# A change to a kernel

A Trainium2 kernel in Tile. Each change is traced through the code before it is run; then its result is given, and at the end why.

## The inputs

From the reference program:

~~~python
D_MODEL = 1024
BATCH = 1
SEQ = 2048
DEPTH = 2
DEC_BATCH = 8
DEC_SEQ = 4
PAST_LEN = 2048
PAGE_SIZE = 128
N_EVEN = (DEPTH + 1) // 2
N_ODD = DEPTH // 2
A_HEADS = 4
A_HEAD_DIM = D_MODEL // 8
A_WIDTH = A_HEADS * A_HEAD_DIM
B_HEADS = 4
B_HEAD_DIM = D_MODEL // 8
B_WIDTH = B_HEADS * B_HEAD_DIM
C_HEADS = 4
C_KEY_WIDTH = D_MODEL // 2
C_VAL_WIDTH = D_MODEL
C_KEY_DIM = C_KEY_WIDTH // C_HEADS
C_VAL_DIM = C_VAL_WIDTH // C_HEADS
C_GATE_RANK = 16
GLA_GATE_NORMALIZER = 16.0
CHUNK = 64
Q_BLOCK = 128
EVEN_IN = 4 * A_WIDTH + 4 * B_WIDTH + B_HEADS
ODD_IN = 2 * C_KEY_WIDTH + 2 * C_VAL_WIDTH + C_GATE_RANK
EPS = 1e-6
kernel_name = 'hgrn2_fox_gla_hybrid_step'
_drawn_inputs = setup_inputs
def setup_inputs(seed: int = 0) -> dict:
    key = jax.random.key(seed)
    ks = jax.random.split(key, 24)
    n_pages = PAST_LEN // PAGE_SIZE
    n_used = DEC_BATCH * n_pages
    n_pool = n_used + (n_used + 3) // 4
    nrm = jax.random.normal
    page_table = jax.random.permutation(ks[0], n_pool)[:n_used].reshape(DEC_BATCH, n_pages).astype(jnp.int32)
    return {
        'x_prompt': nrm(ks[1], (BATCH, SEQ, D_MODEL), jnp.float32),
        'x_sample': nrm(ks[2], (DEC_BATCH, DEC_SEQ, D_MODEL), jnp.float32),
        'cache_fox_k': nrm(ks[3], (N_EVEN, n_pool, PAGE_SIZE, B_HEADS, B_HEAD_DIM), jnp.float32),
        'cache_fox_v': nrm(ks[4], (N_EVEN, n_pool, PAGE_SIZE, B_HEADS, B_HEAD_DIM), jnp.float32),
        'cache_fox_logf': jax.nn.log_sigmoid(8.0 + 0.5 * nrm(ks[5], (N_EVEN, n_pool, PAGE_SIZE, B_HEADS), jnp.float32)),
        'state_hgrn': 0.5 * nrm(ks[6], (N_EVEN, DEC_BATCH, A_HEADS, A_HEAD_DIM, A_HEAD_DIM), jnp.float32),
        'state_gla': nrm(ks[7], (N_ODD, DEC_BATCH, C_HEADS, C_KEY_DIM, C_VAL_DIM), jnp.float32),
        'page_table': page_table,
        'norm_even': 1.0 + 0.1 * nrm(ks[8], (N_EVEN, D_MODEL), jnp.float32),
        'w_in_even': nrm(ks[9], (N_EVEN, D_MODEL, EVEN_IN), jnp.float32) * D_MODEL ** -0.5,
        'b_fox_f': 4.0 + 0.5 * nrm(ks[10], (N_EVEN, B_HEADS), jnp.float32),
        'lb_logits': 0.5 * nrm(ks[11], (N_EVEN + 1, A_WIDTH), jnp.float32),
        'hgrn_gain': 1.0 + 0.1 * nrm(ks[12], (N_EVEN, A_WIDTH), jnp.float32),
        'w_out_even': nrm(ks[13], (N_EVEN, A_WIDTH + B_WIDTH, D_MODEL), jnp.float32) * (A_WIDTH + B_WIDTH) ** -0.5,
        'norm_odd': 1.0 + 0.1 * nrm(ks[14], (N_ODD, D_MODEL), jnp.float32),
        'w_in_odd': nrm(ks[15], (N_ODD, D_MODEL, ODD_IN), jnp.float32) * D_MODEL ** -0.5,
        'w_gla_gate': nrm(ks[16], (N_ODD, C_GATE_RANK, C_KEY_WIDTH), jnp.float32) * C_GATE_RANK ** -0.5,
        'b_gla_gate': 0.1 * nrm(ks[17], (N_ODD, C_KEY_WIDTH), jnp.float32),
        'gla_gain': 1.0 + 0.1 * nrm(ks[18], (N_ODD, C_VAL_WIDTH), jnp.float32),
        'w_out_odd': nrm(ks[19], (N_ODD, C_VAL_WIDTH, D_MODEL), jnp.float32) * C_VAL_WIDTH ** -0.5,
        'final_norm': 1.0 + 0.1 * nrm(ks[20], (D_MODEL,), jnp.float32),
    }
def setup_inputs(seed=0):
    import zlib
    import numpy as np
    out = dict(_drawn_inputs(seed))
    spreads = {}
    factors = {'cache_fox_k': 3.876, 'cache_fox_v': 3.029, 'cache_fox_logf': 59.444}
    for name, (base, spread) in spreads.items():
        noise = np.random.default_rng([zlib.crc32(name.encode()), seed]).standard_normal(out[name].shape)
        drawn = base * np.exp(spread * noise) if base else spread * noise
        out[name] = __import__('jax').numpy.asarray(drawn.astype(out[name].dtype))
    for name, factor in factors.items():
        out[name] = (out[name] * factor).astype(out[name].dtype)
    return out
~~~

## The kernel

This version passes the check below. Parts that the changes do not touch are left out, as marked.

~~~python
from contextlib import ExitStack
import concourse.bass as bass
import concourse.tile as tile
from concourse import mybir
from concourse._compat import with_exitstack
from concourse.masks import make_identity
F32 = mybir.dt.float32
F32R = mybir.dt.float32r
BF16 = mybir.dt.bfloat16
I32 = mybir.dt.int32
I8 = mybir.dt.int8
AF = mybir.ActivationFunctionType
# ... lines 13 to 15 left out
P = 128
D = 1024
KT = D // P
T = 2048
HALF = 1024
DB, DS = 8, 4
TS = DB * DS
NTOK = T + TS
NPG = 16
NH = 4
EPS = 1e-6
WU = 272
LAG_N = 1
ASK = 1
# ... lines 30 to 38 stand in the diff
LIN3_A = 30000.0
# ... lines 40 to 46 stand in the diff
SCALE = 128.0 ** -0.5
LEVELS = (1, 2, 4, 8, 16, 32, 64)
def as32(ap):
    return ap.bitcast(F32)
# ... lines 51 to 65 left out
    for _ in g:
        pass
class Parts(tuple):
    def __new__(cls, both):
        self = super().__new__(cls, (both[:, 0], both[:, 1]))
        self.both = both
        return self
class Kern:
# ... lines 74 to 76 left out
        self.loaded = {}
    def consts(self):
        nc, i = self.nc, self.i
        cp = self.ctx.enter_context(self.tc.tile_pool(name="const", bufs=1))
# ... lines 81 to 86 left out
        self.ident = cp.tile([P, P], F32, name="ident")
# ... lines 88 to 193 left out
        t = pool.tile(shape, F32, tag="rs_t", name=f"rst_{nm}")
        nc.vector.tensor_scalar(t, ss, 1.0 / n, EPS, ALU.mult, ALU.add)
        r = pool.tile(shape, F32, tag="rs_r", name=f"rsr_{nm}")
        nc.gpsimd.tensor_tensor(r, t, self.mhalf[: shape[0]].to_broadcast(shape), ALU.pow)
        return r
    def norm_groups(self, pool, pps, act, hf, get_tile, gain, tags=("gr", "o")):
        nc = self.nc
        tiles = self.ttiles(hf)
        def mk(grp):
            xs = []
            def prep():
                for c0, n in grp:
                    xt = get_tile(c0, n)
                    sq = pool.tile([P, D], BF16, tag="th", name=f"nsq{c0}")
                    ss = pool.tile([P, 1], F32, tag="nss", name=f"nss{c0}")
# ... lines 209 to 212 left out
            def turn():
                c0 = grp[0][0]
                if grp[-1][0] == HALF:
                    self.sam = None
                for k in range(KT):
                    ps = pps.tile([P, 512], F32, tag=tags[k % 2], name=f"nt{c0}_{k}")
                    w = 0
                    for (_, n), xn in zip(grp, xs):
                        nc.tensor.transpose(ps[:, w : w + n], xn[:n, k * P : (k + 1) * P], self.ident[:n, :n])
                        w += n
                    self.split_evac(ps[:, :w], act[0][:, k, c0 : c0 + w], act[1][:, k, c0 : c0 + w],
                                    gain[:, k : k + 1])
# ... lines 225 to 227 left out
    def handover(groups, first, last=iter(())):
        for t in range(len(groups) + 3):
# ... lines 230 to 237 left out
            if t >= 3:
                c = next(first, None)
# ... lines 240 to 242 left out
        yield from first
    def split_evac(self, ps, hi, lo, scale):
        nc = self.nc
        self.last_a = nc.scalar.activation(hi, ps, AF.Copy, scale=scale)
        self.last_v = nc.vector.scalar_tensor_tensor(lo, ps, scale, as32(hi), ALU.mult, ALU.subtract)
    def load_unit(self, pool, w, cols, nm, first=None):
# ... lines 249 to 275 stand in the diff
        nc.tensor.matmul(ps, lh[0], rh[0], start=first, stop=False)
        nc.tensor.matmul(ps, lh[0], rh[1], start=False, stop=False)
        nc.tensor.matmul(ps, lh[1], rh[0], start=False, stop=last)
    def proj_fm(self, pps, act, W, off, M, hf, evac, nm):
        for c0, n in self.segs(hf):
            ps = pps.tile([P, 512], F32, tag="pj", name=f"pf_{nm}{c0}")
            for k in range(KT):
                self.mm3(ps[:M, :n], [x[:, k, off : off + M] for x in W],
# ... lines 284 to 286 left out
    def proj_tm(self, pps, act, W, hf, evac, nm, width=256, pairs=True):
        tl = self.ttiles(hf)
        per = 2 if width == 256 and pairs else 1
        for g in range(0, len(tl), per):
            grp = tl[g : g + per]
# ... lines 292 to 296 left out
            ps = pps.tile([P, per, width], F32, tag="pj", name=f"pt_{nm}{g}")
# ... lines 298 to 303 left out
    def few_rows(self, pps, act, W, c0, nm):
        nc = self.nc
        if self.sam is None:
            self.sam = self.few.tile([P, KT, 2, TS], F32R, tag="sam", name=f"sam_{nm}")
            for j, x in enumerate(act):
                nc.vector.tensor_copy(self.sam[:, :, j], as32(x[:, :, c0 : c0 + TS]))
        ps = pps.tile([P, 2, 256], F32, tag="pj", name=f"pS_{nm}")
# ... lines 311 to 313 left out
        t = self.few.tile([P, 512], F32, tag="c2", name=f"few_{nm}")[:TS, :256].unsqueeze(1)
# ... lines 315 to 318 left out
    def silu2(self, wp, dst, ps, n, nm):
        nc = self.nc
        th = wp.tile([P, 512], F32, tag="th", name=f"th_{nm}")
        nc.scalar.activation(th[:, :n], ps, AF.Tanh, scale=0.5)
        nc.vector.scalar_tensor_tensor(dst, th[:, :n], 1.0, ps, ALU.add, ALU.mult)
    def lin_attn(self, wp, pps, hf, h, dv, q, f, k, v, vs, sg, gain, S, s0, s_out, p_out, ydst, nm):
# ... lines 325 to 327 left out
        sc, scs = self.scT[h % 2], self.scTs[h % 2]
        def pair_sums(x, y, w, tag):
            pd = wp.tile([P, 512], F32, tag="pd", name=f"pd_{nm}{tag}")
# ... lines 331 to 350 left out
        cpb = 512 // dv
        late = []
        def finish(po, g, rows, ncol, cnt):
            ss = wp.tile([P, cpb], F32, tag="ss", name=f"ss_{nm}{g}")
            on = wp.tile([P, cpb, dv], F32, tag="c2", name=f"on_{nm}{g}")
# ... lines 356 to 360 left out
            def out(c0, dcol):
                for t in range(nt):
# ... lines 363 to 368 left out
                    for x in range(2 if g == "S" else 1):
                        yo, src, gate = y[:, :w], py[:, :w], sg[t][:, c0 : c0 + w]
                        if g == "S":
                            src = bass.AP(py.tensor, py.offset + 16 * x, [py.ap[0], [36, 4], [1, DS]])
# ... lines 373 to 377 left out
        def levels(ws):
            for w in ws:
# ... lines 380 to 386 left out
                else:
                    span = max(2 * w, 32)
                    M, N = span - w, span // 2
# ... lines 390 to 395 left out
                    for r in range(0, P, span):
                        src = ps[r : r + M]
# ... lines 398 to 405 left out
                if hf == 0 and w <= 2:
                    ps = pps.tile([P, 4, 64], F32, tag="gr", name=f"gls_{nm}{w}")
                    rhs = q[:, HALF:n].rearrange("p (b two j) -> p b two j", two=2, j=w)[:, :, 1]
                    nc.tensor.matmul(ps[:TS, 0, : TS // 2], k[:, HALF:n], rhs, start=True, stop=True)
                    dst = scs.rearrange("p g (b two j) -> p g b two j", two=2, j=w)[:, :, :, 1]
                    mask = self.mlev[w][:TS, : TS // 2].rearrange("p (b j) -> p b j", j=w)
                    src = ps[:TS, 0, : TS // 2].rearrange("p (b j) -> p b j", j=w)
                    sh = [TS, 4, TS // 2 // w, w]
                    nc.vector.copy_predicated(dst, mask.unsqueeze(1).to_broadcast(sh), src.unsqueeze(1).to_broadcast(sh))
# ... lines 415 to 417 left out
                kv = k[:, :m].rearrange("p (b two j) -> p b two j", two=2, j=w)
                fv = f[:, :m].rearrange("p (b two j) -> p b two j", two=2, j=w)
                t0, t1 = fv[:, :, 0, w - 1 : w], fv[:, :, 1, w - 1 : w]
                nc.vector.tensor_tensor(xv[:, :, 1], xv[:, :, 1], t0.to_broadcast([P, nb, w]), ALU.mult)
# ... lines 422 to 435 stand in the diff
                nc.vector.tensor_tensor(k3[64:], pk[64:r3, 0], as32(k3[64:]), ALU.subtract)
                nc.scalar.activation(v3[:TS], vs, AF.Copy)
                nc.scalar.activation(v3[64:], vs, AF.Copy)
                nc.vector.tensor_tensor(v3[TS:64], vs, as32(v3[:TS]), ALU.subtract)
                ksrc = as32(k3)
            else:
                r3, v3 = TS, vs
                nc.tensor.transpose(pk[:TS, 0], k[:, HALF:n], self.ident)
                ksrc = pk[:TS, 0]
            kpad = [wp.tile([r3, 4, P], F32R if dv == 256 else F32, tag="kt", name=f"kpad_{nm}{j}") for j in range(2)]
            for j in range(2):
                nc.vector.tensor_tensor(kpad[j], ksrc.unsqueeze(1).to_broadcast([r3, 4, P]),
                                        self.rowmask[:r3, 4 * j : 4 * j + 4].unsqueeze(2).to_broadcast([r3, 4, P]),
                                        ALU.mult)
            po = pps.tile([P, cpb, dv], F32, tag="o", name=f"oS_{nm}")
            nc.tensor.matmul(po[:, 0], scs.rearrange("p g t -> p (g t)"), vs, start=True, stop=False)
            yield 300
            dec = f[:, HALF:n].rearrange("p (b t) -> p b t", t=DS)[:, :, DS - 1]
            for half in range(2):
# ... lines 455 to 464 left out
                yield 2.4 * dv
                for x, sb in enumerate(sbs):
                    b0 = 4 * half + x * cpb
                    st = pps.tile([P, cpb, dv], F32, tag="st", name=f"stS_{nm}{b0}")
                    for j in range(cpb):
                        nc.tensor.matmul(st[:, j], kpad[half][:, (b0 + j) % 4], v3, start=True, stop=True)
                    yield 213 * cpb
                    nc.gpsimd.tensor_tensor(sb, sb, dec[:, b0 : b0 + cpb].unsqueeze(2).to_broadcast([P, cpb, dv]),
                                            ALU.mult)
                    nc.vector.tensor_tensor(sb, sb, st, ALU.add)
                    nc.sync.dma_start(s_out[b0 : b0 + cpb].rearrange("b k v -> k b v"), sb)
            fn = finish(po, "S", P, dv, 1)
            yield 440
            fn(HALF, T)
        yield from levels(LEVELS[:2])
        if hf == 0:
# ... lines 481 to 516 stand in the diff
            if len(late) > 1:
                fn, a, b = late.pop(0)
# ... lines 519 to 525 stand in the diff
    def even_half(self, hf, act, wpool, wp, pps, npool, S):
        nc, i, o = self.nc, self.i, self.o
        w = i["w_in_even"][0]
        n = self.ncols(hf)
        sg, v, vs, q, f, k = {}, {}, {}, {}, {}, {}
        def c4(nm):
            return wp.tile([P, HALF + TS], F32, tag="c4", name=nm)
        def unit(cols, nm, run):
            return (lambda first=None: self.load_unit(wpool, w, cols, nm + str(hf), first), run)
        U = {}
        def mk_v(hp):
            def run(W):
                for h in (2 * hp, 2 * hp + 1):
                    v[h] = wp.tile([P, 8, P], F32, tag="v4", name=f"v{hf}{h}")
                    vs[h] = wp.tile([TS, P], F32, tag="vs", name=f"vs{hf}{h}")
                def ev(ps, g, cnt, m):
                    for j, h in enumerate((2 * hp, 2 * hp + 1)):
                        src = ps[:, :, j * P : (j + 1) * P]
# ... lines 544 to 549 left out
        def mk_g(hp):
            def run(W):
                for j in range(2):
                    h = 2 * hp + j
                    sg[h] = wp.tile([P, HALF + TS], F32, tag="sg", name=f"sg{hf}{h}")
# ... lines 555 to 582 left out
                        t = wp.tile([P, 512], F32, tag="c2", name=f"B{which}{hf}{h}{c0}")
# ... lines 584 to 591 left out
        def mk_bkv(hp, which):
            wide = which == "v" and hp == 0
            width = 260 if wide else 256
            def run(W):
                cs = slice(hp * 256, hp * 256 + 256)
                held = []
                def ev(ps, g, cnt, m):
# ... lines 599 to 602 left out
                        held[:] = [wp.tile([P, 2, 256], F32, tag="c2", name=f"B{which}{hf}{hp}{g}")]
# ... lines 604 to 620 left out
                    if which == "k":
                        pk = pps.tile([P, 2, 256], F32, tag="gr", name=f"BkT{hf}{hp}{g}")
# ... lines 623 to 627 left out
                        ks = wp.tile([P, 2, 256], F32, tag="c2", name=f"BkS{hf}{hp}{g}")
# ... lines 629 to 645 left out
        def lin(h):
            return self.lin_attn(wp, pps, hf, h, P, q[h], f[h], k[h], v[h], vs[h], [sg[h]],
                                 self.g_hgrn[:, h : h + 1], S[h], i["state_hgrn"][0, :, h],
                                 o["hgrn_s"][0, :, h], o["hgrn_p"][0, 0, h], [self.yT[0][h]], f"A{hf}{h}")
        return U, lin
    def phase_even(self):
        tc, nc, i = self.tc, self.nc, self.i
        def pool(name, **kw):
# ... lines 654 to 665 stand in the diff
            for hf in range(2):
                def get_x(c0, m, hf=hf):
                    t = wp.tile([P, HALF + TS], F32, tag="c4", name=f"nx{hf}_{c0}")[:, :D]
                    src = i["x_prompt"][0, hf * HALF + c0 : hf * HALF + c0 + m] if c0 < HALF else \
                        i["x_sample"].rearrange("b t d -> (b t) d")
                    self.last_x = nc.sync.dma_start(t[:m], src)
                    return t
                U, lin = self.even_half(hf, act, wpool, wp, pps, nrm, S)
                order = ["v0", "g0", "qf0", "qf1", "Bq0", "Bg0", "v1", "g1", "qf2", "qf3", "Bq1", "Bg1",
                         "Bk0", "Bv0", "Bk1", "Bv1"]
                us = [U[x] for x in order]
                groups = self.norm_groups(nrm, pps, act, hf, get_x, self.g_even)
                first = self.handover(groups, self.dense(us, 0, 1), last)
# ... lines 679 to 685 stand in the diff
                        self.more_consts(wp)
                else:
                    next(first)
                    self.loaded[us[0][0]] = us[0][0]()
                drain(first)
                cost = 20800.0
                drain(self.dense(us, 1, 3))
                drain(mux(lin(0), LIN_E[hf], self.dense(us, 3, 5), 2 * cost))
                drain(mux(lin(1), LIN_E[hf], self.dense(us, 5, 8), 3 * cost))
                drain(self.dense(us, 8, 9))
                drain(mux(lin(2), LIN_E[hf], self.dense(us, 9, 11), 2 * cost))
                drain(mux(lin(3), LIN_E[hf], self.dense(us, 11, 14), 3 * cost))
                drain(self.dense(us, 14, 15))
                last = self.dense(us, 15, 16)
            drain(last)
    def dense(self, us, a, b):
        def ask(x):
            if x < len(us) and us[x][0] not in self.loaded:
                self.loaded[us[x][0]] = us[x][0]()
# ... lines 705 to 730 left out
    def phase_fox(self):
        tc, nc, o = self.tc, self.nc, self.o
        with tc.tile_pool(name="fe", bufs=2, reuse_waits="tile") as f1, \
                tc.tile_pool(name="fx", bufs=2, reuse_waits="tile") as f0, \
                tc.tile_pool(name="fpa", bufs=2, space=PSUM, reuse_waits="tile") as pp1, \
                tc.tile_pool(name="fpb", bufs=2, space=PSUM, reuse_waits="tile") as pp0:
            fx = Pool(f0, {"vh": 5, "vl": 5, "P": 17, "th": 3, "tl": 3, "sg": 2, "y": 1},
# ... lines 738 to 746 left out
            with tc.tile_pool(name="fs", bufs=1, side="right", reuse_waits="tile") as s0:
# ... lines 748 to 751 left out
                prompt = self.fox_prompt(fx, pps, ntri, caus)
                drain(mux(prompt, FOX_P, self.fox_sample(fs, pps), FOX_S))
    def load_split(self, fx, src, nm, tag):
        nc = self.nc
        r = fx.tile([P, 512], F32, tag="raw", name=f"raw_{nm}")
        if len(src.shape) == 3:
            nc.sync.dma_start(r.rearrange("p (c d) -> p c d", d=src.shape[2]), src)
        else:
            nc.sync.dma_start(r, src)
        hi = fx.tile([P, 512], F32R, tag=tag + "h", name=f"h_{nm}")
        lo = fx.tile([P, 512], F32R, tag=tag + "l", name=f"l_{nm}")
        nc.scalar.activation(hi, r, AF.Copy)
        nc.gpsimd.tensor_tensor(lo, r, as32(hi), ALU.subtract)
        return hi, lo
# ... lines 766 to 771 stand in the diff
                cbs[h] = fx.tile([P, T], F32, tag="cb", name=f"cb{h}")
            cb = cbs[h]
            pc = pps.tile([P, 4, P], F32, tag="t", name=f"pc{h}{g}")
            for c in range(4):
# ... lines 776 to 784 left out
        def loads(h, G):
            gs = slice(G * 512, (G + 1) * 512)
            Q[h, G] = self.load_split(fx, self.qTd[h][:, gs], f"q{h}{G}", "q")
# ... lines 788 to 791 left out
            SG[h, G] = fx.tile([P, 512], F32, tag="sg", name=f"fsg{h}{G}")
            nc.sync.dma_start(SG[h, G], self.sgd[h][:, gs])
        def scores(h, G, b):
# ... lines 795 to 801 left out
            for j in range(G + 1):
# ... lines 803 to 805 left out
                lt = fx.tile([P, 512], F32, tag="P", name=f"L{h}{tb}{j}")
                L.append((lt, w))
                parts = [(0, 512, cb[:, j * 512 : j * 512 + 512])] if j < G else \
                    ([(0, b * P, cb[:, j * 512 : j * 512 + b * P])] if b else []) + [(b * P, (b + 1) * P, cm)]
                for a, e, bs in parts:
# ... lines 811 to 815 left out
            nm = fx.tile([P, 8], F32, tag="st1", name=f"nm{h}{tb}")
# ... lines 817 to 819 left out
            if G:
                nc.vector.reduce_sum(nm[:, 1:2], nm[:, 2 : 3 + G], axis=mybir.AxisListType.X)
                nc.vector.reciprocal(nm[:, 1:2], nm[:, 1:2])
            else:
                nc.vector.reciprocal(nm[:, 1:2], nm[:, 2:3])
            for lt, w in L:
# ... lines 826 to 857 stand in the diff
        groups = [(h, G) for h in range(NH) for G in range(4)]
        loads(0, 0)
        pv, ns = iter(()), 0
        for j, (h, G) in enumerate(groups):
            rows = []
            for b in range(4):
                rows.append((yield from scores(h, G, b)))
                if b == 0 and j + 1 < len(groups):
                    loads(*groups[j + 1])
                for _ in range(ns // 4):
# ... lines 868 to 871 left out
            po = pps.tile([P, 512], F32, tag="o", name=f"fo{h}{G}")
            if j + 1 < len(groups):
                pv, ns = values(h, G, rows, po, 0, 4), 4 * (G + 1)
        yield from values(h, G, rows, po, 0, 2)
        yield from values(h, G, rows, po, 2, 4)
    def fox_sample(self, fs, pps):
# ... lines 878 to 880 left out
        def one(shape, name, dt=F32):
# ... lines 882 to 885 left out
        def page(cache, b, j):
            b0, nb = (0, DB) if cache == "cache_fox_k" else (b // 4 * 4, 4)
# ... lines 888 to 894 left out
            if cache == "cache_fox_k":
                first, step = j % 4 == 0, 1
            else:
                first, step = b == b0, 4
# ... lines 899 to 938 left out
        psf = pps.tile([P, NH, P], F32, tag="sc", name="psf")
        for h in range(NH):
            pt = pps.tile([P, 512], F32, tag="kt", name=f"lfT{h}")
            nc.tensor.transpose(pt[:, :P], lfp[:, :, h], self.ident)
            lt = fs.tile([P, 512], F32, tag="kt", name=f"lfTs{h}")
# ... lines 944 to 964 left out
        def turn(n):
            c, b, h = n // (DB * NH), n // NH % DB, n % NH
            if h == 0:
                pages[c, b] = [page("cache_fox_k", b, 4 * c + j) for j in range(4)]
            pgs = pages[c, b]
            pk = pps.tile([P, 512], F32, tag="kt", name=f"pkt{c}{b}{h}")
            for j in range(4):
                nc.tensor.transpose(pk[:, j * P : (j + 1) * P], pgs[j][:, h * P : (h + 1) * P], self.ident)
            kt = fs.tile([P, 512], F32, tag="kt", name=f"kts{c}{b}{h}")
            if n % 3 == 0:
                nc.scalar.activation(kt, pk, AF.Copy)
            else:
                nc.vector.tensor_copy(kt, pk)
            return kt
        LAG = 2
        kts = {}
        total = 4 * DB * NH
        sc = None
# ... lines 983 to 990 left out
                sc = pps.tile([P, 512], F32, tag="sc", name=f"sc{c}")
# ... lines 992 to 1004 left out
        sc = pps.tile([P, 512], F32, tag="sc", name="scn")
# ... lines 1006 to 1018 left out
        for g in range(4):
            pt = pps.tile([P, 4, NH, DB, DS], F32, tag="kt", name=f"ppt{g}")
# ... lines 1021 to 1027 left out
        pt = pps.tile([P, 4, NH, DB, DS], F32, tag="kt", name="pptn")
# ... lines 1029 to 1031 left out
        oS = fs.tile([P, 512], F32, tag="kt", name="oS")
        nc.gpsimd.memset(oS, 0.0)
        for g in range(2):
            pv = pps.tile([P, 512], F32, tag="sc", name=f"pv{g}")
# ... lines 1036 to 1047 left out
            pt = pps.tile([P, NH, 4, 32], F32, tag="kt", name=f"oT{g}")
            for h in range(NH):
                nc.tensor.transpose(pt[:, h].rearrange("p b r -> p (b r)"), oS[:, h * P : (h + 1) * P], self.ident)
            for h in range(NH):
                nc.vector.tensor_tensor(ys[:, h, 4 * g : 4 * g + 4], pt[:, h, :, 4 * h : 4 * h + 4],
                                        sgs[:, h, 16 * g : 16 * g + 16].rearrange("p (b t) -> p b t", t=DS), ALU.mult)
            yield 440
# ... lines 1055 to 1063 stand in the diff
                w = min(256, m - s)
                hi, lo = (x[:, :, c0 + s : c0 + s + w] for x in act)
# ... lines 1066 to 1074 stand in the diff
        if not first:
            return self.x1d[dc : dc + m]
        return i["x_prompt"][0, dc : dc + m] if dc < T else i["x_sample"].rearrange("b t d -> (b t) d")
    def out_units(self, hf, layer, act, wpool, wp, pps, x2=None, done=None):
        nc, i = self.nc, self.i
        w = i[("w_out_even", "w_out_odd")[layer]][0]
        def mk(u):
            cs = slice(u * 256, (u + 1) * 256)
            def ev(ps, g, cnt, m):
                c0 = self.ttiles(hf)[g][0]
                if x2 is None:
                    t = wp.tile([P, 2, 256], F32, tag="c2", name=f"xo{layer}{hf}{u}{g}")
                    src = self.rows(hf, c0, m * cnt, layer == 0)[:, cs].rearrange("(g p) d -> p g d", g=cnt)
                    nc.sync.dma_start(t[:m, :cnt], src)
                    nc.vector.tensor_tensor(t[:m, :cnt], ps, t[:m, :cnt], ALU.add)
                    dst = self.rows(hf, c0, m * cnt, False)[:, cs].rearrange("(g p) d -> p g d", g=cnt)
                    nc.sync.dma_start(dst, t[:m, :cnt])
                else:
                    for j in range(cnt):
                        d = x2[g + j][:m, cs]
                        nc.vector.tensor_tensor(d, ps[:, j], d, ALU.add)
                        if done:
# ... lines 1097 to 1103 stand in the diff
        nc, i, o = self.nc, self.i, self.o
        w = i["w_in_odd"][0]
        n = self.ncols(hf)
        q, f, k, v, vs, sg = {}, {}, {}, {}, {}, {}
        rT = wp.tile([80, HALF + TS], F32R, tag="rT", name=f"rT{hf}")
        def c4(nm):
            return wp.tile([P, HALF + TS], F32, tag="c4", name=nm)
        def unit(cols, nm, run):
            return (lambda: self.load_unit(wpool, w, cols, nm + str(hf)), run)
        def mk_v(h):
            width = 272 if h == 0 else 256
            def run(W):
                v[h] = wp.tile([P, 8, 256], F32, tag="v8", name=f"vC{hf}{h}")
                vs[h] = wp.tile([TS, 256], F32, tag="vs", name=f"vsC{hf}{h}")
                def ev(ps, g, cnt, m):
# ... lines 1119 to 1122 left out
                    if h == 0:
                        rt = wp.tile([P, 5, 16], F32, tag="rt", name=f"rt{hf}{g}")
                        rh = wp.tile([P, 16], F32R, tag="rh", name=f"rh{hf}{g}")
# ... lines 1126 to 1140 left out
                    ps = pps.tile([P, 512], F32, tag="pj", name=f"z{nm}{c0}")
# ... lines 1142 to 1157 left out
        def mk_g(h):
            def run(W):
                nm = f"C{hf}{h}"
                sg[h] = []
                for t in range(2):
                    s = wp.tile([P, HALF + TS], F32, tag="sg", name=f"sg{t}{nm}")
                    sg[h].append(s)
                    yield from self.proj_fm(pps, act, W, t * P, P, hf, lambda ps, c0, m: self.silu2(
                        wp, s[:, c0 : c0 + m], ps, m, f"{nm}{t}{c0}"), f"{nm}g{t}")
            return unit([(2048 + h * 256, 256)], f"Cg{h}", run)
        us = []
        for h in range(NH):
            us += [mk_v(h), mk_qk(h), mk_g(h)]
        def lin(h):
            return self.lin_attn(wp, pps, hf, h, 256, q[h], f[h], k[h], v[h], vs[h], sg[h],
                                 self.g_gla[:, 2 * h : 2 * h + 2], S[h], i["state_gla"][0, :, h],
                                 o["gla_s"][0, :, h], o["gla_p"][0, 0, h],
                                 [self.yT[1][2 * h + t] for t in range(2)], f"C{hf}{h}")
        return us, lin
    def phase_odd(self):
        tc, nc, i, o = self.tc, self.nc, self.i, self.o
        def pool(name, **kw):
            return tc.tile_pool(name=name, bufs=1, reuse_waits="tile", **kw)
# ... lines 1181 to 1190 stand in the diff
                def get(c0, m):
                    t = wp.tile([P, HALF + TS], F32, tag="c4", name=f"x1r{hf}{c0}")[:, :D]
                    nc.sync.dma_start(t[:m], self.rows(hf, c0, m, False))
                    return t
                return get
            def final_norm(hf, c0, m, xt):
                sq = wp.tile([P, D], BF16, tag="th", name=f"fsq{hf}{c0}")
                ss = wp.tile([P, 1], F32, tag="nss", name=f"fss{hf}{c0}")
                nc.scalar.activation(sq[:m], xt, AF.Square, accum_out=ss[:m])
                r = self.rstd(wp, ss[:m], [m, 1], D, f"f{hf}{c0}")
                nc.vector.scalar_tensor_tensor(xt, xt, r, gb[:m], ALU.mult, ALU.mult)
                dst = o["y_p"][0, hf * HALF + c0 : hf * HALF + c0 + m] if m == P else \
                    o["y_s"].rearrange("b t d -> (b t) d")
                nc.sync.dma_start(dst, xt)
            def out0(hf):
                return self.out_units(hf, 0, act, wpool, wp, pps)
            def ask(us):
                self.loaded[us[0][0]] = us[0][0]()
            def layer(hf, us):
                drain(self.dense(us, 1, 3))
                for h in range(3):
                    drain(mux(lin(h), LIN_O[hf], self.dense(us, 3 * h + 3, 3 * h + 6), 66000.0))
            def start(hf, us, last, get):
                tags = ("gr", TAG1 if hf else "o")
                return self.handover(self.norm_groups(wp, pps, act, hf, get, self.g_odd, tags),
                                     self.dense(us, 0, 1), last)
# ... lines 1217 to 1231 stand in the diff
            ask(us)
            drain(start(0, us, self.dense(ou, 3, 4), lambda c0, n: x1[c0 // P]))
            layer(0, us)
            us1, lin1 = self.odd_half(1, act, wpool, wp, pps, S)
            def second():
                ou = out0(1)
                self.y_to_act(1, 0, act)
                yield from self.dense(ou, 0, 3)
                ask(us1)
                yield from start(1, us1, self.dense(ou, 3, 4), get_x1(1))
            drain(mux(lin(3), LIN3_A, second(), 130000.0))
            lin = lin1
            layer(1, us1)
            gb = wp.tile([P, HALF + TS], F32, tag="rT", name="gb")[:, :D]
            nc.sync.dma_start(gb, i["final_norm"].unsqueeze(0).to_broadcast([P, D]))
            ssq = wp.tile([P, 8, NH], F32, tag="sam", name="ssq")
            def done(u, j, xt, cs):
                sq = wp.tile([P, D], BF16, tag="th", name=f"fsq1{j}{u}")
# ... lines 1250 to 1253 left out
                ss = wp.tile([P, 1], F32, tag="nss", name=f"fss1{j}")
# ... lines 1255 to 1261 left out
            def third():
                ou = self.out_units(0, 1, act, wpool, wp, pps)
# ... lines 1264 to 1271 left out
                    t = wp.tile([P, 8, 256], F32, tag="v8", name=f"fx{c0}").rearrange("p a b -> p (a b)")[:, :D]
# ... lines 1273 to 1276 left out
class Pool:
    def __init__(self, pool, bufs, *others):
        self.pool, self.bufs, self.others = pool, bufs, others
    def tile(self, shape, dt, tag, name):
        for o in self.others:
            if tag in o.bufs:
                return o.tile(shape, dt, tag, name)
        if isinstance(self.bufs.get(tag), str):
            tag = self.bufs[tag]
        return self.pool.tile(shape, dt, tag=tag, name=name, bufs=self.bufs.get(tag))
# ... lines 1287 to 1300 left out
def kernel(**inputs):
# ... lines 1302 to 1305 left out
    arrays, ins, outs = {}, {}, {}
# ... lines 1307 to 1309 left out
        ins[name] = nc.dram_tensor(f"in_{name}", a.shape, mybir.dt.from_np(a.dtype), kind="ExternalInput").ap()
    for name, shape in OUT_SHAPES:
        outs[name] = nc.dram_tensor(f"out_{name}", shape, F32, kind="ExternalOutput").ap()
# ... lines 1313 to 1316 left out
~~~

## The check

Each version is built for the chip and then run in the instruction-level simulator with its race detector on. The run must end, and the outputs must be finite and agree with the reference within bounds. A version can fail by a data race, a semaphore race, a deadlock, NaN or inf, wrong values, a read of memory that it has not written, or a refusal by the build. The simulator fills memory that was never written with NaN and refuses most reads of bytes that still belong to an earlier tile. Tile gives a tile its slot at its first write; tiles of one tag take their slots in the order in which the code first writes them, while other ready work may be reordered; a deadlock over slots is found when the kernel is built. The race detector takes semaphore waits and drains, with what follows from them, as order. Queue order serves between TensorE's matmuls and transposes, except in the row-tile case below; on another engine it does not order a compute instruction's write after an earlier compute instruction's read, whatever the distance. It also counts as data races, when nothing orders them, two engines on one PSUM bank and 32-partition quadrant, reads included; two matmuls from different row tiles of one tiling mode into one bank and quadrant; and two Pool instructions in which different Q7 cores both read or both write the same 16 partitions, the cores being counted from each operand's start partition. A wait on an engine's compute instruction covers its earlier compute instructions. Most reads of SBUF or PSUM bytes last written under another tensor's name are refused, padding included.

## Change 1, to the kernel above

~~~diff
--- before.py
+++ after.py
@@ -30,9 +30,18 @@
 S0 = 12000.0
 SC_C = 700.0
 Z_C = 4000.0
+OC4 = 6
+OC2 = 4
+EC2 = 4
+EWR = 2
+ETH = 2
+EY = 3
+OY = 2
+VPOOL = 1
 TAG1 = "o"
 PRT = ("st", "o")
-ANCH = (0, 0)
+GATE = -6
+NG = 2
 WSPLIT = 4
 FOX_S = 300000.0
 FOX_P = 270000.0
@@ -40,7 +49,7 @@
 LIN_E = (21000.0, 17000.0)
 LIN_O = (31000.0, 23000.0)
 LIN3_B = 30000.0
-YPOOL = (2, 4, 6)
+YPOOL = (2, 6)
 DEC = 3000.0
 PV_C = 3500.0
 NEG = -1e30
@@ -249,27 +258,23 @@
         nc = self.nc
         width = sum(n for _, n in cols)
         W = Parts(pool.tile([P, 2, KT, WU], F32R, tag="w", name=f"w_{nm}"))
-        wh, wl = W
         h = KT // WSPLIT
         for a in range(WSPLIT):
             if first and a:
-                wr = first.tile([P, HALF + TS], F32, tag="sg", name=f"wr_{nm}{a}")[:, : h * WU]
-                wr = wr.rearrange("p (k c) -> p k c", c=WU)
+                raw = self.few.tile([P, h * width], F32, tag=first, name=f"wr_{nm}{a}")
+                raw = raw.rearrange("p (k c) -> p k c", c=width)
             else:
-                wr = pool.tile([P, h, WU], F32, tag="wr", name=f"wr_{nm}{a}")
+                raw = pool.tile([P, h, WU], F32, tag="wr", name=f"wr_{nm}{a}")[:, :, :width]
             off = 0
             for c, n in cols:
                 src = w[a * h * P : (a + 1) * h * P, c : c + n].rearrange("(k p) c -> p k c", p=P)
-                if n < 64:
-                    with nc.allow_non_contiguous_dma(reason="a few columns"):
-                        nc.sync.dma_start(wr[:, :, off : off + n], src)
-                else:
-                    nc.sync.dma_start(wr[:, :, off : off + n], src)
+                with nc.allow_non_contiguous_dma(reason="a few columns"):
+                    nc.sync.dma_start(raw[:, :, off : off + n], src)
                 off += n
-            hi = wh[:, a * h : (a + 1) * h, :width]
-            nc.scalar.activation(hi, wr[:, :, :width], AF.Copy)
+            hi, lo = (x[:, a * h : (a + 1) * h, :width] for x in W)
+            nc.scalar.activation(hi, raw, AF.Copy)
             eng = nc.vector if first and a % 2 else nc.gpsimd
-            eng.tensor_tensor(wl[:, a * h : (a + 1) * h, :width], wr[:, :, :width], as32(hi), ALU.subtract)
+            eng.tensor_tensor(lo, raw, as32(hi), ALU.subtract)
         return W
     def mm3(self, ps, lh, rh, first, last):
         nc = self.nc
@@ -422,14 +427,14 @@
                 nc.gpsimd.tensor_tensor(kv[:, :, 0], kv[:, :, 0], t1.to_broadcast([P, nb, w]), ALU.mult)
                 nc.vector.tensor_tensor(t1, t1, t0, ALU.mult)
         def decode():
-            xpad = wp.tile([P, DB, TS], F32, tag="xpad", name=f"xpad_{nm}")
+            xpad = wp.tile([P, DB, TS], F32, tag="vp" if dv == 256 else "xpad", name=f"xpad_{nm}")
             nc.gpsimd.tensor_tensor(xpad, q[:, HALF:n].unsqueeze(1).to_broadcast([P, DB, TS]), self.bmask, ALU.mult)
             pk = pps.tile([P, 4, P], F32, tag="gr", name=f"ktS_{nm}")
             if dv == 256:
                 r3 = 3 * TS
                 hl = wp.tile([P, 512], F32R, tag="pd", name=f"hl_{nm}")
                 k3, v3 = hl[:r3, 256:384], hl[:r3, :256]
-                kr = wp.tile([P, 512], F32, tag="c2", name=f"kr_{nm}")[:, :r3]
+                kr = wp.tile([P, 512], F32, tag="vp", name=f"kr_{nm}")[:, :r3]
                 nc.vector.tensor_copy(kr.rearrange("p (g t) -> p g t", t=TS), k[:, HALF:n].unsqueeze(1).to_broadcast([P, 3, TS]))
                 nc.tensor.transpose(pk[:r3, 0], kr, self.ident)
                 nc.scalar.activation(k3, pk[:r3, 0], AF.Copy)
@@ -481,36 +486,64 @@
             yield from mux(decode(), DEC, levels(LEVELS[2:]), 5000.0)
         else:
             yield from levels(LEVELS[2:])
-        kts = []
-        for g in range(2):
+        split = dv == 256
+        def parts(src, tag, nm2, eng):
+            t = Parts(wp.tile([P, 2] + list(src.shape[1:]), F32R, tag=tag, name=f"{tag}_{nm}{nm2}"))
+            nc.scalar.activation(t[0], src, AF.Copy)
+            eng.tensor_tensor(t[1], src, as32(t[0]), ALU.subtract)
+            return t
+        def turn(g, cnt):
             pk = pps.tile([P, 4, P], F32, tag="gr", name=f"kt_{nm}{g}")
-            for c in range(4):
-                ch = 4 * g + c
+            for c in range(cnt):
+                ch = cnt * g + c
                 nc.tensor.transpose(pk[:, c], k[:, ch * P : (ch + 1) * P], self.ident)
+            if split:
+                return parts(pk[:, :cnt], "kt", f"k{g}", nc.vector)
             kt = wp.tile([P, 4, P], F32, tag="kt", name=f"kts_{nm}{g}")
             nc.scalar.activation(kt, pk, AF.Copy)
-            kts.append(kt)
-            yield 440
+            return kt
+        def vpart(ch):
+            return parts(v[:, ch], "vp", str(ch), (nc.gpsimd, nc.vector)[ch % 2] if VPOOL else nc.vector)
+        if not split:
+            kts = []
+            for g in range(2):
+                kts.append(turn(g, 4))
+                yield 440
         for g in range(8 // cpb):
             st = pps.tile([P, cpb, dv], F32, tag="st", name=f"st_{nm}{g}")
             po = pps.tile([P, cpb, dv], F32, tag="o", name=f"o_{nm}{g}")
-            for c in range(cpb):
-                ch = g * cpb + c
-                nc.tensor.matmul(st[:, c], kts[ch // 4][:, ch % 4], v[:, ch], start=True, stop=True)
-            yield cpb * 1.7 * dv
+            if split:
+                if g == 0:
+                    kt, vp = turn(0, 2), [vpart(0), vpart(1)]
+                sp = parts(sc[:, 2 * g : 2 * g + 2], "pd", f"s{g}", nc.vector)
+                yield 220
+                for c in range(2):
+                    self.mm3(st[:, c], [x[:, c] for x in kt], vp[c], True, True)
+            else:
+                for c in range(cpb):
+                    ch = g * cpb + c
+                    nc.tensor.matmul(st[:, c], kts[ch // 4][:, ch % 4], v[:, ch], start=True, stop=True)
+            yield cpb * (1.25 if split else 1.7) * dv
             for c in range(cpb):
                 ch = g * cpb + c
                 first = hf == 0 and ch == 0
-                cur, nxt = S[:, ch % 2], S[:, (ch + 1) % 2]
+                cur, nxt = S[ch % 2], S[(ch + 1) % 2]
+                if split:
+                    self.mm3(po[:, c], [x[:, c] for x in sp], vp[c], True, first)
+                    if ch < 6:
+                        vp[c] = vpart(ch + 2)
+                    if c == 0 and g < 3:
+                        kt = turn(g + 1, 2)
                 if not first:
-                    nc.tensor.matmul(po[:, c], q[:, ch * P : (ch + 1) * P], cur, start=True, stop=False)
-                nc.tensor.matmul(po[:, c], sc[:, ch], v[:, ch], start=first, stop=True)
+                    nc.tensor.matmul(po[:, c], q[:, ch * P : (ch + 1) * P], cur, start=not split, stop=split)
+                if not split:
+                    nc.tensor.matmul(po[:, c], sc[:, ch], v[:, ch], start=first, stop=True)
                 if first:
                     nc.vector.tensor_copy(nxt, st[:, c])
                 else:
                     nc.vector.scalar_tensor_tensor(nxt, cur, f[:, (ch + 1) * P - 1 : (ch + 1) * P], st[:, c],
                                                    ALU.mult, ALU.add)
-                yield 3.4 * dv
+                yield (2.95 if split else 3.4) * dv
             fn = finish(po, g, P, dv, cpb)
             c0 = g * cpb * P
             late.append((fn, c0, hf * HALF + c0))
@@ -519,7 +552,7 @@
                 fn(a, b)
                 yield 440
         if hf == 1:
-            nc.sync.dma_start(p_out, S[:, 0])
+            nc.sync.dma_start(p_out, S[0])
         for fn, a, b in late:
             yield 440
             fn(a, b)
@@ -654,12 +687,13 @@
             return tc.tile_pool(name=name, bufs=1, reuse_waits="tile", **kw)
         with pool("act", side="right") as ap, pool("w", side="right") as w0, pool("wl", side="right") as wp1, \
                 pool("wk") as wp0, pool("nrm") as n0, pool("stt") as sp, pool("ps", space=PSUM) as pp0:
-            wpool = Pool(w0, {"w": 2, "wr": 3})
-            wp = Pool(wp0, {"c4": 7, "sam": 1, "v4": 3, "sg": 3, "pd": 1, "kt": 2, "y": 2, "xpad": 1, "vs": 3,
-                            "ss": 2, "rs_t": 2, "rs_r": 2}, Pool(wp1, {"c2": 4, "th": 2}))
+            wpool = Pool(w0, {"w": 2, "wr": EWR})
+            wp = Pool(wp0, {"c4": 7, "sam": 1, "v4": 3, "sg": 3, "pd": 1, "kt": 2, "y": EY, "xpad": 1, "vs": 3,
+                            "ss": 2, "rs_t": 2, "rs_r": 2}, Pool(wp1, {"c2": EC2, "th": ETH}))
             pps = Pool(pp0, {"pj": 3, "gr": 2, "st": 1, "o": 2})
             nrm = Pool(n0, {"th": 1, "nss": 4, "rs_t": 4, "rs_r": 4})
-            S = [sp.tile([P, 2, P], F32, name=f"S{h}") for h in range(NH)]
+            S1 = sp.tile([P, P], F32, name="Sx")
+            S = [(sp.tile([P, P], F32, name=f"S{h}"), S1) for h in range(NH)]
             act = self.alloc_act(ap)
             self.few = wp
             last = iter(())
@@ -679,7 +713,7 @@
                 if hf == 0:
                     groups[0][0]()
                     groups[0] = (lambda: None, groups[0][1])
-                    self.loaded[us[0][0]] = us[0][0](wp)
+                    self.loaded[us[0][0]] = us[0][0]("sg")
                     drain(first)
                     with tc.issue_after(self.last_x.ins), tc.issue_after(self.last_a.ins), \
                             tc.issue_after(self.last_v.ins):
@@ -766,6 +800,7 @@
     def fox_prompt(self, fx, pps, ntri, caus):
         nc = self.nc
         cbs, K, V, Q, SG = {}, {}, {}, {}, {}
+        self.turns = []
         self.sample_done = False
         def bias(h, g):
             if g == 0:
@@ -826,32 +861,38 @@
                 nc.gpsimd.tensor_scalar(lt[:, :w], lt[:, :w], nm[:, 1:2], 0.5, ALU.mult, ALU.mult)
             return L
         def values(h, G, rows, po, b1, b2):
-            ns = 4 * G + b2
+            ns, per = 4 * G + b2, 4 // (b2 - b1)
             c1, c2 = b1 * P, b2 * P
             alone = self.sample_done
-            def turn(s):
-                b0 = max(b1, s - 4 * G)
-                c0 = b0 * P
-                tag = "kt" if alone and s % 2 else "t"
-                pt = pps.tile([P, 512], F32, tag=tag, name=f"pt{h}{G}{b1}{s}")
-                for b in range(b0, b2):
-                    nc.tensor.transpose(pt[:, b * P : (b + 1) * P],
-                                        rows[b][s // 4][0][:, (s % 4) * P : (s % 4 + 1) * P], self.ident)
-                th = fx.tile([P, 512], F32R, tag="th", name=f"th{h}{G}{b1}{s}")
-                tl = fx.tile([P, 512], F32R, tag="tl", name=f"tl{h}{G}{b1}{s}")
-                a = nc.scalar.activation(th[:, c0:c2], pt[:, c0:c2], AF.Copy)
-                v = nc.vector.tensor_tensor(tl[:, c0:c2], pt[:, c0:c2], as32(th[:, c0:c2]), ALU.subtract)
-                if (b1, s) == ANCH:
-                    self.anchor = a, v
-                return th, tl, c0
-            ahead = [turn(s) for s in range(2 if alone else 1)]
-            for s in range(ns):
-                if s + len(ahead) < ns:
-                    ahead.append(turn(s + len(ahead)))
-                th, tl, c0 = ahead.pop(0)
-                vv = [x[:, (s % 4) * P : (s % 4 + 1) * P] for x in V[h, s // 4]]
-                self.mm3(po[:, c0:c2], vv, [th[:, c0:c2], tl[:, c0:c2]], s == 0, s == ns - 1)
-                yield (c2 - c0) * 2.1
+            def turn(j):
+                tag = "kt" if alone and j % 2 else "t"
+                pt = pps.tile([P, 512], F32, tag=tag, name=f"pt{h}{G}{b1}{j}")
+                w, parts = 0, []
+                for s in range(j * per, min(j * per + per, ns)):
+                    b0 = max(b1, s - 4 * G)
+                    w = max(w, b0 * P if per == 1 else 0)
+                    parts.append((s, w, b0 * P))
+                    for b in range(b0, b2):
+                        nc.tensor.transpose(pt[:, w : w + P], rows[b][s // 4][0][:, (s % 4) * P : (s % 4 + 1) * P],
+                                            self.ident)
+                        w += P
+                th = fx.tile([P, 512], F32R, tag="th", name=f"th{h}{G}{b1}{j}")
+                tl = fx.tile([P, 512], F32R, tag="tl", name=f"tl{h}{G}{b1}{j}")
+                a = parts[0][1]
+                self.turns.append((
+                    nc.scalar.activation(th[:, a:w], pt[:, a:w], AF.Copy),
+                    nc.vector.tensor_tensor(tl[:, a:w], pt[:, a:w], as32(th[:, a:w]), ALU.subtract)))
+                return th, tl, parts
+            nj = -(-ns // per)
+            ahead = [turn(j) for j in range(2 if alone else 1)]
+            for j in range(nj):
+                if j + len(ahead) < nj:
+                    ahead.append(turn(j + len(ahead)))
+                th, tl, parts = ahead.pop(0)
+                for s, a, c0 in parts:
+                    vv = [x[:, (s % 4) * P : (s % 4 + 1) * P] for x in V[h, s // 4]]
+                    self.mm3(po[:, c0:c2], vv, [x[:, a : a + c2 - c0] for x in (th, tl)], s == 0, s == ns - 1)
+                yield sum(c2 - c0 for _, _, c0 in parts) * 2.1
             y = fx.tile([P, 512], F32, tag="y", name=f"fy{h}{G}{b1}")
             nc.vector.tensor_tensor(y[:, c1:c2], po[:, c1:c2], SG[h, G][:, c1:c2], ALU.mult)
             nc.scalar.dma_start(self.yT[0][NH + h][:, G * 512 + c1 : G * 512 + c2], y[:, c1:c2])
@@ -1055,9 +1096,10 @@
         for h in range(NH):
             nc.sync.dma_start(self.yT[0][NH + h][:, T : T + TS], ys[:, h].rearrange("p b t -> p (b t)"))
         self.sample_done = True
-    def y_to_act(self, hf, layer, act):
+    def y_to_act(self, hf, layer, act, gates=()):
         nc = self.nc
         y = self.yT[layer]
+        gates = list(gates)
         self.sam = None
         for c0, m, dc in self.pieces(hf):
             for s in range(0, m, 256):
@@ -1066,9 +1108,14 @@
                 nc.sync.dma_start(as32(lo), y[:, :, dc + s : dc + s + w].rearrange("k p t -> p k t"))
                 for k in range(0, KT, 2):
                     h2, l2 = hi[:, k : k + 2], lo[:, k : k + 2]
-                    nc.scalar.activation(h2, as32(l2), AF.Copy)
                     eng = nc.gpsimd if layer == 0 and k in YPOOL else nc.vector
-                    eng.tensor_tensor(l2, as32(l2), as32(h2), ALU.subtract)
+                    with ExitStack() as st:
+                        if gates:
+                            for g in gates[0]:
+                                st.enter_context(self.tc.issue_after(g.ins))
+                            gates = gates[1:] or gates
+                        nc.scalar.activation(h2, as32(l2), AF.Copy)
+                        eng.tensor_tensor(l2, as32(l2), as32(h2), ALU.subtract)
     def rows(self, hf, c0, m, first):
         i = self.i
         dc = T if c0 >= HALF else hf * HALF + c0
@@ -1097,7 +1144,7 @@
                             done(u, g + j, x2[g + j], cs)
                         if layer == 0 and u == 3:
                             nc.sync.dma_start(self.rows(hf, c0 + j * P, m, False), x2[g + j][:m])
-            return (lambda: self.load_unit(wpool, w, [(u * 256, 256)], f"o{layer}{hf}{u}"),
+            return (lambda first=None: self.load_unit(wpool, w, [(u * 256, 256)], f"o{layer}{hf}{u}", first),
                     lambda W: self.proj_tm(pps, act, W, hf, ev, f"o{layer}{hf}{u}", pairs=not done or u < 3))
         return [mk(u) for u in range(4)]
     def odd_half(self, hf, act, wpool, wp, pps, S):
@@ -1181,10 +1228,12 @@
         with pool("act2", side="right") as ap, pool("w2") as w0, pool("c2") as c0, pool("stt2") as sp, \
                 pool("gwk") as wp0, pool("gps", space=PSUM) as pp0:
             wpool = Pool(w0, {"w": 2, "wr": 2})
-            wp = Pool(wp0, {"c4": 6, "sam": 1, "pd": 1, "kt": 2, "y": 2, "xpad": 1, "v8": 2, "vs": 2, "rT": 1,
-                            "ss": 2, "rs_t": 2, "rs_r": 2, "sg": 3, "rt": 2, "rh": 2, "nss": 2}, Pool(c0, {"c2": 4, "th": "c2"}))
+            wp = Pool(wp0, {"c4": OC4, "sam": 1, "pd": 1, "kt": 2, "y": OY, "vp": 2, "v8": 2, "vs": 2, "rT": 1,
+                            "ss": 2, "rs_t": 2, "rs_r": 2, "sg": 3, "rt": 2, "rh": 2, "nss": 2}, Pool(c0, {"c2": OC2, "th": "c2"}))
             pps = Pool(pp0, {"pj": 3, "gr": 2, "st": 1, "o": 2})
-            S = [sp.tile([P, 2, 256], F32, name=f"SG{h}") for h in range(NH)]
+            S1 = sp.tile([P, 256], F32, name="SGx")
+            S = [sp.tile([P, 256], F32, name=f"SG{h}") for h in range(NH)]
+            S = [(x, S1) for x in S]
             act = self.alloc_act(ap)
             self.few = wp
             def get_x1(hf):
@@ -1217,15 +1266,15 @@
             def row_tiles(hf, first):
                 r = []
                 for j, (c0, m) in enumerate(self.ttiles(hf)):
-                    t = wp.tile([P, HALF + TS], F32, tag="c4" if j < 6 else "sg", name=f"row{hf}_{j}")[:, :D]
+                    t = wp.tile([P, HALF + TS], F32, tag="c4" if j < OC4 else "sg", name=f"row{hf}_{j}")[:, :D]
                     nc.sync.dma_start(t[:m], self.rows(hf, c0, m, first))
                     r.append(t)
                 return r
             x1 = []
             ou = self.out_units(0, 0, act, wpool, wp, pps, x1)
-            with tc.issue_after(self.anchor[0].ins), tc.issue_after(self.anchor[1].ins):
-                ask(ou)
-                self.y_to_act(0, 0, act)
+            with tc.issue_after(self.turns[-15][0].ins):
+                self.loaded[ou[0][0]] = ou[0][0]("c2")
+            self.y_to_act(0, 0, act, self.turns[GATE:])
             x1 += row_tiles(0, True)
             drain(self.dense(ou, 0, 3))
             us, lin = self.odd_half(0, act, wpool, wp, pps, S)
~~~

### Trace

1. The hunks, in order.
- Constants: `EWR = 2`, `EY = 3`, `GATE = -6` and others; `ANCH` is removed; `YPOOL = (2, 6)`.
- `load_unit`: `first` becomes a tag name; `raw` comes from `self.few` with shape `[P, h * width]`.
- `decode`: at dv 256, `xpad` and `kr` move to tag `vp`.
- `lin_attn`: at dv 256, split matmuls with hi/lo tiles under tags `kt`, `vp`, `pd`; `S` is indexed as a pair.
- `p_out` reads `S[0]`.
- Even pools: `wr` 3→2, `y` 2→3; `S[h] = (S{h}, Sx)` with `Sx` shared by the heads.
- The first load is called with `"sg"`.
- `fox_prompt`: `self.turns`; `values` packs `per` steps into one PSUM tile.
- `y_to_act`: `issue_after` gates.
- `out_units`: the lambda takes `first`.
- Odd pools: `xpad` is replaced by `vp: 2`; `SGx` is shared.
- `row_tiles` uses `OC4` = 6, the old value.
- `phase_odd` start: load with `"c2"`, gates from `self.turns`.

2. `load_unit`. `h = 8 // 4 = 2`. With width ≤ 272, `raw` is at most 544 fp32, below an `sg` tile (1056). The `"c2"` call has width 256, giving 512 fp32, the size of a `c2` tile. Three `raw` tiles against 3 `sg` or 4 `c2` slots. `self.few = wp` precedes both calls. Each `raw` is fully written by the DMAs over `cols`, then read by `hi` and `lo`. With `wr` at 2, quarter a+2 waits only on the readers of quarter a, written earlier in the code.

3. Does the shared `S1` lose a state? Chunk 0 writes `S[1]` (with `tensor_copy` when first, otherwise from `cur = S[0]`), chunk 1 reads `S[1]` and writes `S[0]`, and chunk 7 writes `S[0]`. After a half the state sits in the head's own tile, which `p_out` reads and hf 1 chunk 0 reads. `S1` is written at chunk 0 before it is read at chunk 1. The `lin(h)` generators are drained one at a time, so heads never interleave in trace order.

4. Tag `vp` in `decode`, 2 slots. `xpad` (256 fp32) and `kr` (512) hold both slots, sized 2·256·4 = 2 KiB. `kr` is freed after its transpose and `xpad` after the decode matmuls (lines left out). `mux(decode(), ...)` ends before the first `vpart`, so the slots come back.

5. Tag `vp` in the main loop. g=0 writes `vpart(0)`, `vpart(1)`. At c=0, `mm3(po[:, 0], sp, vp[0])` is the last reader of vp0, since both `st` groups were traced earlier; `vpart(2)` follows and takes its slot. At c=1 the same holds for vp1 and `vpart(3)`. At g=2, ch 4 and 5 make parts 6 and 7; at g=3, `ch < 6` is false. The `st` matmuls of g use parts 2g and 2g+1.

6. Tags `kt` and `pd`. `kt` parts are `[P,2,2,128]`, 2 KiB, equal to the old tile. `turn(g + 1, 2)` transposes chunks 2g+2 and 2g+3 into a `gr` bank; `kt` is rebound after the `st` matmuls of g. `sp` is `[P,2,2,128]` if `sc[:, ch]` is 128 wide, as the old matmul into 128 partitions implies; one `pd` slot, and sp(g+1) waits on the `po` matmuls of g, traced earlier. In `parts`, the vector subtract reads `t[0]`, so it follows the scalar read of the same `pk` bank. The GpSimd branch reads only SBUF, all operands starting at partition 0.

7. PSUM bits for `po`, cpb 2, one bank. c=0: `mm3` start clears the bank's bits, writes columns 0:256, two more accumulate, then the `q @ cur` matmul has `start=False, stop=True` and adds. c=1's start comes after c=0's group is complete; the Trainium skill, "PSUM — Partial Sum Buffer", states that a start clears bits and leaves data. For `first`, `mm3` closes the group itself. The interposed transposes target `gr`, another bank. `st` groups are likewise sequential. The group mixes F32R and F32 matmuls, both 128 rows by 128 output partitions, so no row tiles differ.

8. Are unwritten parts of `sc` read? `sc[:, 2g:2g+2]` covers the same bytes that the old matmuls read as `sc[:, ch]`, all 128 partitions.

9. `values` with (0,4): `per = 1`. For s below 4G, b0 = 0, w runs 0→512. For s = 4G+2, b0 = 2, w starts 256, ends 512; `a = 256`, `c0 = 256`, rhs `256:512`. Same as before.

10. `values` with (0,2), G=3: ns 14, per 2, nj 7. j=0: s0 at 0:256, s1 at 256:512. j=6: s12 at 0:256; s13 has b0 = 1, columns 256:384, c0 = 128, output `po[:,128:256]`, rhs width 128. Evacuation covers 0:384, all written. With (2,4): ns 16, nj 8; j=7: s14 b0 = 2, 0:256; s15 b0 = 3, 256:384, output `po[:,384:512]`. `rows[3]` has blocks to s=15, `rows[2]` to 14. `s == 0` start in the second call clears bits only. The y multiply of the first call reads the same `po` tile, so Tile's same-bank tracking separates it from the second call's matmuls. `ahead` depth is unchanged, against `th`, `tl` at 3.

11. Gates: can `issue_after` close a cycle? The last group gives 7 + 8 = 15 turns, so `turns[-15]` is the first turn of the (0,2) call, the old `ANCH = (0, 0)`. `turns[-6:]` are j=2..7 of the (2,4) call. The instructions gated in `y_to_act` write `act` and depend on the `yT[0]` load and the `act2` space. No turn reads anything produced in `phase_odd`, so edges run from earlier-traced to later-traced only.

12. Removed gating. The vector anchor no longer covers the weight load, and DMAs on sync were never covered by these engine-local edges. Ungated: vector subtracts for a=1,3 depend on `hi`, which is gated. `c2` tiles wait for space of the released fox pools; the pool placement lines are left out. A vector instruction is scheduled only once its slot exists, and a cycle would show at build.

13. Does `y_to_act` read `yT[0]` before it is stored? The first piece covers tokens 0:256 of all heads, stored in earlier groups; the last group stores columns 1536:2048, outside hf 0. The loads are traced after the stores, so the DRAM dependency is as before.

14. Space. Even: `wr` −2176 B, `y` +2048 B if `[P,512]` (shape left out), `S` from 4096 B to 5·512 = 2560 B; net shrink. Odd: `vp` 4096 B against `xpad` 1024 B, +3072; `S` from 8192 B to 5120 B, −3072; net zero. If `pd` and `kt` stay at 2 KiB, as step 6 gives, nothing grows.

15. Precision: hi·hi + hi·lo + lo·hi drops only lo·lo, second order in the F32R rounding.

16. Weighing. No fault follows from the printed lines. The riskiest new access is the rewrite of a `vp` slot, closed by `vp[c] = vpart(ch + 2)` standing after the last reader `self.mm3(po[:, c], ...)`. Residual risks are a builder refusal of the mixed-dtype group or a slot cycle around the gates. The forecast is a pass.

Verdict before the run: it passes the check (chance of passing: 72 in 100).

### Result

The version passed the check.

## Why change 1 passed

A near version deadlocked:

~~~text
DeadlockException: Deadlock detected!
Tile S1_99 (needed by I-2607, InstTensorScalarPtr from kernel.py::544) is waiting for a slot of tag 'S1' (without tag= or offset=, a tile's tag is its name) of pool 'stt' (bufs=1); all of that tag's slots are held by S1_97.
Tile st_A011_2625 (needed by I-2627, InstMatmult from kernel.py::525) is waiting for a slot of tag 'st' of pool 'ps' (bufs=1); all of that tag's slots are held by st_A010_2546.
Tile pd_A02d1_3097 (needed by I-3100, InstTensorTensor from kernel.py::337) is waiting for a slot of tag 'pd' of pool 'wk' (bufs=1); all of that tag's slots are held by pd_A02d0_3058.
[cut]
~~~

From that version to this one:

~~~diff
--- before.py
+++ after.py
@@ -693,5 +693,5 @@
             pps = Pool(pp0, {"pj": 3, "gr": 2, "st": 1, "o": 2})
             nrm = Pool(n0, {"th": 1, "nss": 4, "rs_t": 4, "rs_r": 4})
-            S1 = sp.tile([P, P], F32, name="S1")
+            S1 = sp.tile([P, P], F32, name="Sx")
             S = [(sp.tile([P, P], F32, name=f"S{h}"), S1) for h in range(NH)]
             act = self.alloc_act(ap)
@@ -1232,5 +1232,5 @@
                             "ss": 2, "rs_t": 2, "rs_r": 2, "sg": 3, "rt": 2, "rh": 2, "nss": 2}, Pool(c0, {"c2": OC2, "th": "c2"}))
             pps = Pool(pp0, {"pj": 3, "gr": 2, "st": 1, "o": 2})
-            S1 = sp.tile([P, 256], F32, name="SG")
+            S1 = sp.tile([P, 256], F32, name="SGx")
             S = [sp.tile([P, 256], F32, name=f"SG{h}") for h in range(NH)]
             S = [(x, S1) for x in S]
~~~

The change replaces each head's two-slot state with a pair `(S{h}, S1)` whose second tile serves all heads. It holds because chunk 0 writes the shared tile before chunk 1 reads it, chunk 7 leaves the state in the head's own tile, and each `lin(h)` is drained before the next.

The fragile line is `S1 = sp.tile([P, P], F32, name="Sx")`. The deciding rule comes from the message: without `tag=` or `offset=`, a tile's tag is its name, and pool 'stt' has `bufs=1`. In the near version the shared tile was named "S1", which `name=f"S{h}"` also yields for h = 1, so two tiles shared one slot. S1_97, the shared tile (created first, before S0 and head 1's tile), took the slot during head 0 and holds it until head 3 of the second half. S1_99, head 1's state, needs it at its first write, `scalar_tensor_tensor(nxt, cur, ...)` at ch 1, which matches the InstTensorScalarPtr named. The waits on 'st' and 'pd' likely queue behind that stall. "Sx" equals none of S0 to S3, so five tiles get five slots. The second rename, "SG" to "SGx", plays no part in this fault, since "SG" equals none of SG0 to SG3. Before the change only `S{h}` stood in that pool, each name unique. A deadlock over slots is found at build, so no program reaches a chip.

The trace in hindsight. The forecast was right. Step 3 decided the state logic: write before read on the shared tile, final state in `S[0]`, heads drained in turn. The trace never tested the name "Sx" against `f"S{h}"`; step 14 counted five slots, 5·512 = 2560 B, on that untested assumption, and step 16 ranked the `vp` rewrite riskiest instead. Steps 4, 6, 8, 12 and 14 rested on left-out lines: the decode matmuls, the shape of `sc`, pool placement, the shape of `y`. The pass settles the two open doubts for the build and simulator: no refusal of the mixed F32R/F32 group, no slot cycle around the gates. On a chip: not run.

To carry over. When a change adds a tile without `tag=` to a `bufs=1` pool, expand every formatted name in that pool, such as `f"S{h}"`, and confirm the new name differs from all of them. Equal names share one slot and deadlock when both tiles must be live together.
